# A change to a kernel

A Trainium2 kernel in raw Bass. Each change is traced through the code before it is run; then its result is given, and at the end why.

## The inputs

From the reference program:

~~~python
D_MODEL = 1024
BATCH = 1
SEQ = 512
DEPTH = 1
HEAD_DIM = 64
MIX_WIDTH = D_MODEL
A_WIDTH = MIX_WIDTH // 2
B_WIDTH = MIX_WIDTH - A_WIDTH
A_HEADS = A_WIDTH // HEAD_DIM
B_HEADS = B_WIDTH // (2 * HEAD_DIM)
DIL_PATTERNS = ((128, 1), (512, 4), (2048, 16))
BAND_BLOCK = 128
Q_BLOCK = 128
N_EXPERTS = 32
TOP_K = 4
D_FF = D_MODEL
SWIGLU_LIMIT = 7.0
SWIGLU_ALPHA = 1.702
MOE_BLOCK = 128
RMS_EPS = 1e-6
ATTN_SCALE = HEAD_DIM ** -0.5
IN_SIZES = (A_WIDTH, A_WIDTH, A_WIDTH, B_WIDTH, B_WIDTH, B_WIDTH)
IN_WIDTH = sum(IN_SIZES)
IN_SPLITS = tuple(int(v) for v in np.cumsum(IN_SIZES)[:-1])
CHUNK = 64
EPS = 1e-6
SSM_WIDTH = 512
SSM_GROUP = 16
SSM_GROUPS = SSM_WIDTH // SSM_GROUP
SSM_STATE = 64
DT_MIN = 1e-3
DT_MAX = 1e-1
ATT_HEADS = 8
HEAD_DIM_2 = 128
ATT_WIDTH = ATT_HEADS * HEAD_DIM_2
N_BRANCHES = 2
IN_COLS = SSM_WIDTH + 3 * ATT_WIDTH + ATT_HEADS + N_BRANCHES * D_MODEL
PEER_HEADS = 8
PEER_KEYS = 128
PEER_EXPERTS = PEER_KEYS * PEER_KEYS
PEER_QUERY = 256
def setup_inputs(seed=0):
    out = dict(first_inputs(seed))
    for name, value in second_inputs(seed + 1).items():
        if name != "x":
            out[name + "_2"] = value
    return out
def setup_inputs(seed=0):
    import zlib
    import numpy as np
    out = dict(_drawn_inputs(seed))
    spreads = {}
    factors = {'norm1_g': 2.876,
     'a_q_norm_g': 8.0,
     'a_k_norm_g': 8.0,
     'b_q_norm_g': 5.492,
     'b_k_norm_g': 4.921,
     'lambda_q1': 8.0,
     'lambda_q2': 3.049,
     'diff_norm_g': 4.054,
     'b_router': 4.961,
     'b_gate_up': 8.0,
     'b_down': 8.0,
     'mix_norm_g_2': 6.57,
     'ssm_a_re_2': 64.0,
     'ssm_a_im_2': 37.848,
     'ssm_log_step_2': 38.888,
     'ssm_b_re_2': 51.016,
     'ssm_b_im_2': 50.744,
     'ssm_c_re_2': 49.728,
     'ssm_c_im_2': 51.296,
     'q_norm_g_2': 8.0,
     'k_norm_g_2': 8.0,
     'ffn_norm_g_2': 25.499}
    for name, (base, spread) in spreads.items():
        noise = np.random.default_rng([zlib.crc32(name.encode()), seed]).standard_normal(out[name].shape)
        drawn = base * np.exp(spread * noise) if base else spread * noise
        out[name] = jnp.asarray(drawn.astype(out[name].dtype))
    for name, factor in factors.items():
        out[name] = (out[name] * factor).astype(out[name].dtype)
    return out
~~~

## The kernel

This version passes the check below. Parts that the changes do not touch are left out, as marked.

~~~python
import math
from contextlib import ExitStack
import numpy as np
import concourse.bass as bass
from concourse import mybir
F32 = mybir.dt.float32
BF16 = mybir.dt.bfloat16
F32R = mybir.dt.float32r
I32 = mybir.dt.int32
U32 = mybir.dt.uint32
ALU = mybir.AluOpType
ACT = mybir.ActivationFunctionType
AX = mybir.AxisListType
ds = bass.ds
P = 128
SEQ = 512
TT = SEQ // P
D = 1024
KT = D // P
CH = 512
EPS = 1e-6
# ... lines 22 to 24 left out
NE, TOPK = 32, 4
DFF = 1024
NBLK = (SEQ * TOPK + NE * (P - 1)) // P + 1
SWIGLU_LIMIT, SWIGLU_ALPHA = 7.0, 1.702
SSM_G, SSM_H, SSM_N = 32, 16, 64
PAIRS, PW, SUB = SSM_G // 2, 2 * SSM_H, 4
FH, FHD = 8, 128
# ... lines 32 to 36 left out
        self.sem, self.n, self.i, self.per = sem, 0, None, 0
    def on(self, eng):
        self.eng = eng
        return self
# ... lines 41 to 43 left out
        at = self.n if self.i is None else self.base + self.i * self.per + (self.n - self.base)
        wait(self.eng, self.sem, at)
    def go(self, ins):
        ins.then_inc(self.sem, 1)
        self.n += 1
    def loop(self, i, per):
        self.i, self.per, self.base = i, per, self.n
# ... lines 51 to 58 left out
def emit(nc, t, out, ctx):
    era = []
    def sem(name):
        stack = ctx.enter_context(ExitStack())
        s = stack.enter_context(nc.semaphore(name))
        era.append((stack, s))
        return s
# ... lines 66 to 74 left out
    def sb(stack, name, shape, dt=F32):
        return stack.enter_context(nc.sbuf_tensor(name, shape, dt))
    ps = ctx.enter_context(nc.psum_tensor("ps", [P, 8, CH], F32))
    dve_steps, act_steps, pool_steps = Steps(sem("dve_steps")), Steps(sem("act_steps")), Steps(sem("pool_steps"))
    s_sc, s_ga, s_yg = sem("slots_scattered"), sem("expert_rows_here"), [sem(f"y_rows{k}") for k in range(TT * TOPK)]
    era.clear()
    x_sb = sb(ctx, "x_sb", [P, TT, D])
    ident = sb(ctx, "ident", [P, P])
    ones = sb(ctx, "ones", [P, P])
    tri_before = sb(ctx, "tri_before", [P, P])
    tri_upto = sb(ctx, "tri_upto", [P, P])
    iota_row = sb(ctx, "iota_row", [P, P])
    small = sb(ctx, "small", [P, 64])
    mag_sub = sb(ctx, "mag_sub", [P, PAIRS])
    d_b, d_c, d_turn = (nc.dram_tensor(f"ssm_{x}", [4, P, 1024], F32, kind="Internal").ap() for x in ("b", "c", "turn"))
    y_rows = nc.dram_tensor("y_rows", [NBLK * P, D], F32, kind="Internal").ap()
# ... lines 91 to 175 left out
    def turn(pe, src, s_done, s_taken, kt=KT, banks=(4, 5), at=0, ready=None):
# ... lines 177 to 184 left out
    def turned(act, dst, s_done, s_taken, kt=KT, banks=(4, 5), at=0):
# ... lines 186 to 188 left out
    def turned_high(act, dst, s_done, s_high, kt=KT):
# ... lines 190 to 192 left out
    def turned_low(dve, dst, s_high, s_taken, kt=KT):
# ... lines 194 to 201 left out
    def inverse_root(dve, mean, root, tmp, s_root):
        dve.wait_ge(*s_root)
        dve_steps(dve.reciprocal(root, root))
        dve_steps(dve.tensor_tensor(tmp, root, root, ALU.mult))
        dve_steps(dve.tensor_tensor(tmp, tmp, mean, ALU.mult))
        dve_steps(dve.tensor_scalar(tmp, tmp, -0.5, 1.5, ALU.mult, ALU.add))
        dve_steps(dve.tensor_tensor(mean, root, tmp, ALU.mult))
    def attend(block, name, heads, per, dv, dims, source, scale_of, gain_col, bias_of, make_bias, v_of, o_dst, tens):
        qkn, qT, kT, S, PT, nmin, den = (tens[k] for k in ("qkn", "qT", "kT", "S", "PT", "nmin", "den"))
        RS, RP, RB = 5, 3, 3
# ... lines 212 to 214 left out
        s_nq, s_nk, s_tq, s_tk, s_q, s_k, s_sc, s_s, s_p, s_pt, s_pte, s_pv, s_o = (
            sem(f"{name}_{x}") for x in ("q_normed", "k_normed", "q_turned", "k_turned", "q_here", "k_here", "scores", "shifted", "probs",
                                         "probs_turned", "probs_t_here", "values", "heads"))
# ... lines 218 to 358 left out
    mod = sb(first, "mod", [P, 6 * D])
# ... lines 360 to 372 left out
    stage = ExitStack()
    RING = 3
    BANKS_A = 4
# ... lines 376 to 398 left out
    with nc.Block() as block:
        @block.gpsimd
        def _(pool):
# ... lines 402 to 410 left out
            pool.iota(iota_row[:, :], [[1, P]], base=0, channel_multiplier=0,
                      allow_small_or_imprecise_dtypes=True).then_inc(s_const, 1)
            pool.iota(negdist[:, :], [[1, SEQ]], base=-(SEQ - P), channel_multiplier=-1,
                      allow_small_or_imprecise_dtypes=True).then_inc(s_const, 1)
# ... lines 415 to 628 left out
        def _(pe):
            pe.wait_ge(s_sig, 2)
            for n in range(12):
# ... lines 632 to 634 left out
                for k in range(KT):
                    mm = pe.matmul(ps[:, n % BANKS_A, :], c_rep[:, k, :], wbuf[n % RING][:, k * CH:(k + 1) * CH],
                                   start=(k == 0), stop=(k == KT - 1))
                mm.then_inc(s_mm_a, 1)
                if n == 3:
                    for b in range(8):
# ... lines 641 to 643 left out
                        for x in range(4):
                            pair, c = divmod(4 * b + x, 2)
                            tr = pe.transpose(ps[:, 4 + b % 2, x * P:(x + 1) * P],
                                              b_pow[:, c, pair, :, :].rearrange("p s w -> p (s w)"), ident[:, :])
                        tr.then_inc(s_lbt, 1)
                if n == 6:
                    pe.wait_ge(s_el, 2)
                    pe.wait_ge(s_blh, 8)
                    for b in range(4):
                        for x in range(4):
                            pair = 4 * b + x
                            for c in range(2):
                                mm = pe.matmul(ps[0:PW, 4 + b, x * P:(x + 1) * P], bc_in[:, 0, pair, c, :],
# ... lines 657 to 660 left out
    rms = small[:, 8:12]
    root, tmp = small[:, 12:16], small[:, 16:20]
    def norm_block(name, block, gain, g_src, scale_at, shift_at, hh, hTT, gemm=None, evac=None, weights_moving=True, next_loads=None,
                   keep=None):
        s_ss, s_sq, s_root, s_g, s_h, s_tp, s_tpe, s_tph = (
            sem(f"{name}_{x}") for x in ("sums", "mean", "root", "gain", "h", "turned", "taken", "turned_high"))
# ... lines 667 to 728 left out
    stage = ExitStack()
    hT = [sb(stage, f"hT_{x}", [P, KT, SEQ], F32R) for x in ("high", "low")]
    gain = sb(stage, "gain", [P, D])
# ... lines 732 to 736 left out
    stage = ExitStack()
# ... lines 738 to 747 left out
    tens = dict(qkn=sb(stage, "qkn", [P, 2, 2, TT, P]), qT=sb(stage, "qT", [P, 3, SEQ]), kT=sb(stage, "kT", [P, 3, 2, SEQ]),
                S=sb(stage, "S", [P, 5, SEQ]), PT=sb(stage, "PT", [P, 3, TT, P]), nmin=sb(stage, "nmin", [P, 10]),
# ... lines 750 to 799 left out
        at = kinds[2 * (n // 4) + c] + n % 4 * P
# ... lines 801 to 808 left out
        at = 2 * SEQ + i * HD if i < 8 else 5 * SEQ + (i - 8) // 2 * 2 * HD
# ... lines 810 to 828 left out
    with nc.Block() as block:
# ... lines 830 to 842 left out
        def _(dve):
# ... lines 844 to 849 left out
            mean = small[:, 24:40]
# ... lines 851 to 856 left out
            for m in range(TT):
                dve_steps(dve.tensor_tensor(ob_out[:, m, :, :], ob_out[:, m, :, :],
                                            mean[:, 4 * m:4 * m + 4].unsqueeze(2).to_broadcast([P, 4, P]), ALU.mult))
                dve_steps(dve.tensor_tensor(ob_out[:, m, :, :], ob_out[:, m, :, :],
                                            diff_g.unsqueeze(1).to_broadcast([P, 4, P]), ALU.mult))
    stage.close()
    def out_projection(name, src, w, gate_at, prepare=None, ready=None):
        stage = ExitStack()
        srcT = [sb(stage, f"{name}T_{x}", [P, KT, SEQ], F32R) for x in ("high", "low")]
        scr = sb(stage, f"{name}_scr", [P, CH])
        gemm = Gemm(stage, name, [(1, CH, lambda n: w[0, :, :]), (1, CH, lambda n: w[1, :, :])])
        s_tp, s_tpe, s_tph = (sem(f"{name}_{x}") for x in ("turned", "taken", "turned_high"))
        with nc.Block() as block:
# ... lines 870 to 878 left out
            def _(pe):
                turn(pe, lambda m, k: src[:, m, k * P:(k + 1) * P], s_tp, s_tpe, ready=ready)
                pe.wait_ge(s_tpe, KT)
                gemm.products(pe, lambda c, k, m: srcT[c][:, k, m * P:(m + 1) * P])
            @block.vector
            def _(dve):
                def add(n, i, m, bank):
                    xs = x_sb[:, m, n * CH:(n + 1) * CH]
                    if gate_at is None:
                        dve.tensor_tensor(xs, bank, xs, ALU.add).then_inc(gemm.s_bank, 1)
                    else:
                        dve_steps(dve.tensor_tensor(scr[:, :], bank, mod[:, gate_at + n * CH:gate_at + (n + 1) * CH], ALU.mult))
                        dve.sem_inc(gemm.s_bank, 1)
                        dve_steps(dve.tensor_tensor(xs, xs, scr[:, :], ALU.add))
                dve_steps.on(dve)
                if prepare is not None:
                    prepare(dve)
                turned_low(dve, srcT, s_tph, s_tpe)
                gemm.first(dve, gemm.low)
                gemm.split(dve, gemm.low, add)
        stage.close()
    out_projection("mix", o_mix, t["w_out"], 2 * D)
    att.close()
    moe = ExitStack()
    gate = sb(moe, "gate", [P, TT, TOPK])
    gate_all = sb(moe, "gate_all", [P, TT, NE])
    dest_i = sb(moe, "dest_i", [P, TOPK, TT], I32)
    slot_ids = sb(moe, "slot_ids", [P, NBLK + 1], I32)
# ... lines 907 to 920 stand in the diff
    top_v = sb(route, "top_v", [P, TT, 8])
    top_i = sb(route, "top_i", [P, TT, 8], U32)
    top_f = sb(route, "top_f", [P, TT, TOPK])
    gsum = sb(route, "gsum", [P, TT])
    onehot = sb(route, "onehot", [P, TOPK, TT, NE])
    rtmp4 = sb(route, "rtmp4", [P, TT, NE])
    chosen = sb(route, "chosen", [P, TT, NE])
    count = sb(route, "count", [P, NE])
    nblocks = sb(route, "nblocks", [P, NE])
    ends = sb(route, "ends", [P, NE])
# ... lines 931 to 975 stand in the diff
                    pe.matmul(ps[:, 1, m * NE:(m + 1) * NE], (tri_before if n == m else ones)[:, :], chosen[:, n, :],
                              start=(n == 0), stop=(n == m))
# ... lines 978 to 1055 stand in the diff
    sg = sb(stage, "sg", [P, CH])
    um = sb(stage, "um", [P, CH])
# ... lines 1058 to 1071 stand in the diff
            def gather(j):
                pool.wait_ge(s_xt, j * 2 + 2)
                pool.tensor_copy(cur[:, :], slot_ids[:, ds(j, 1)]).then_inc(s_cur, 1)
                pool.wait_ge(s_cur, 1)
                pool.sem_clear(s_cur)
# ... lines 1077 to 1083 stand in the diff
            pool.wait_ge(s_rowf, 3)
            used = pool.value_load(used_i[0:1, 0:1], min_val=1, max_val=NBLK - 1)
            with pool.Fori(0, NBLK - 1) as j:
                with pool.If(j < used):
                    gather(j + 1)
        @block.sync
# ... lines 1090 to 1107 stand in the diff
                    for n in range(AHEAD, UNITS):
                        load(j, e, n)
                    e = sp.value_load(blk_i[0:1, ds(j + 1, 1)], min_val=0, max_val=NE - 1)
                    for n in range(AHEAD):
                        load(j + 1, e, n)
        @block.tensor
        def _(pe):
            def turn_rows(j):
                pe.wait_ge(s_ga, (j + 1) * 16)
                for half in range(2):
                    for n in range(4):
                        k = half * 4 + n
                        tr = pe.transpose(ps[:, half, n * P:(n + 1) * P], xe[:, k * P:(k + 1) * P], ident[:, :])
# ... lines 1121 to 1127 stand in the diff
                    def unit(n, bank, lhs, half, first, last, between=None):
                        pe.wait_ge(s_wl, j * UNITS + (RAW + n + 1))
                        for k in range(4):
                            if between is not None and k == 2:
                                between()
                            tile = slice(k * P, (k + 1) * P)
                            mm = three(pe, ps[:, bank, :], lhs[0][:, half, tile], lhs[1][:, half, tile],
                                       w_hi[:, n % SPLIT, k * CH:(k + 1) * CH], w_lo[:, n % SPLIT, k * CH:(k + 1) * CH],
                                       first and k == 0, last and k == 3)
                        return mm
                    def gate_up(c):
                        bank = halves[c]
                        unit(2 * c, bank, (xT_hi, xT_lo), 0, True, False).then_inc(s_used, 1)
                        unit(2 * c + 1, bank, (xT_hi, xT_lo), 1, False, False)
                        if c == 0:
                            pe.wait_ge(s_pick, j + 1)
                        pe.matmul(ps[:, bank, :], pick[:, :], b_part[:, bank * CH:(bank + 1) * CH],
                                  start=False, stop=True).then_inc(s_used, 1)
                    def turn_hidden(half):
                        pe.wait_ge(s_act, j * 2 + half + 2)
                        for n in range(4):
                            tr = pe.transpose(ps[:, 4 + half, n * P:(n + 1) * P], hid[:, half, n * P:(n + 1) * P],
                                              ident[:, :])
                        tr.then_inc(s_at, 1)
                    def down(half):
                        pe.wait_ge(s_hl, j * 2 + half + 1)
                        for c in range(2):
                            if half == 0:
                                pe.wait_ge(s_y, j * 2 + c + 1)
                            between = (lambda: turn_hidden(1)) if half == 0 and c == 1 else None
                            unit(8 + 2 * half + c, 6 + c, (hidT_hi, hidT_lo), half, half == 0, half == 1, between).then_inc(s_used, 1)
                    pe.wait_ge(s_xl, j * 2 + 2)
# ... lines 1160 to 1168 left out
        def _(act):
            def high(j, n):
                act.wait_ge(s_raw[n % RAW], (j * 2 + (n // RAW + 1)) * 16)
                act.wait_ge(s_used, j * UNITS + n + 1)
                act.activation(w_hi[:, n % SPLIT, :], w_raw[:, n % RAW, :], ACT.Copy).then_inc(s_wh, 1)
            def rows_high(j):
                for half in range(2):
                    act.wait_ge(s_xt, j * 2 + 2 + half + 1)
# ... lines 1177 to 1182 left out
            def store_before(j):
# ... lines 1184 to 1187 left out
                act.wait_ge(s_y, j * 2 + 2)
                act.dma_start(y_rows[ds((j - 1) * P, P), :], y_sb[:, :]).then_inc(s_st, 16)
            def sigmoid(j, half):
                act.wait_ge(s_gm, j * 2 + half + 1)
                act.activation(sg[:, :], gm[:, :], ACT.Sigmoid, scale=SWIGLU_ALPHA).then_inc(s_sg, 1)
            def hidden_high(j, half):
                act.wait_ge(s_at, j * 2 + half + 1)
                act.activation(hidT_hi[:, half, :], ps[:, 4 + half, :], ACT.Copy).then_inc(s_hh, 1)
            def body(j, first):
                high(j, 3)
                high(j, 4)
                sigmoid(j, 0)
# ... lines 1200 to 1206 left out
                sigmoid(j, 1)
# ... lines 1208 to 1210 left out
                hidden_high(j, 1)
                high(j + 1, 0)
                rows_high(j + 1)
                high(j + 1, 1)
                high(j + 1, 2)
            body(0, True)
            used = act.value_load(used_i[0:1, 0:1], min_val=1, max_val=NBLK - 1)
            with act.Fori(1, NBLK) as j:
                with act.If(j < used):
                    body(j, False)
            store_before(used)
            act.wait_ge(s_st, used * 16 + 16)
            act.sem_inc(s_done, 1)
        @block.vector
        def _(dve):
            def low(j, n):
                dve.wait_ge(s_wh, j * UNITS + n + 1)
                dve.tensor_tensor(w_lo[:, n % SPLIT, :], w_raw[:, n % RAW, :], w_hi[:, n % SPLIT, :].bitcast(F32),
                                  ALU.subtract).then_inc(s_wl, 1)
            def rows_low(j):
                for half in range(2):
                    dve.wait_ge(s_xh, j * 2 + half + 1)
                    dve.tensor_tensor(xT_lo[:, half, :], ps[:, half, :], xT_hi[:, half, :].bitcast(F32),
                                      ALU.subtract).then_inc(s_xl, 1)
            dve_steps.on(dve)
# ... lines 1236 to 1249 stand in the diff
                with dve.If(j < used):
                    def clamp_gate(half):
                        dve.wait_ge(s_act, j * 2 + half + 1)
                        dve.wait_ge(s_used, j * UNITS + (SPLIT + 4 * half + 2))
                        dve.tensor_scalar(gm[:, :], ps[:, half, :], SWIGLU_LIMIT, None, ALU.min).then_inc(s_gm, 1)
                    def gate_times_sigmoid(half):
                        dve.wait_ge(s_sg, j * 2 + half + 1)
                        dve.tensor_tensor(gm[:, :], gm[:, :], sg[:, :], ALU.mult).then_inc(s_es, 1)
                    def hidden(half):
                        dve.wait_ge(s_used, j * UNITS + (SPLIT + 4 * half + 4))
                        dve.tensor_scalar(um[:, :], ps[:, 2 + half, :], SWIGLU_LIMIT, -SWIGLU_LIMIT, ALU.min,
                                          ALU.max).then_inc(s_es, 1)
                        dve.wait_ge(s_es, j * 4 + half * 2 + 2)
                        dve.scalar_tensor_tensor(out=hid[:, half, :], in0=um[:, :], scalar=1.0, in1=gm[:, :],
                                                 op0=ALU.add, op1=ALU.mult).then_inc(s_act, 1)
                    def hidden_low(half):
                        dve.wait_ge(s_hh, j * 2 + half + 1)
                        dve.tensor_tensor(hidT_lo[:, half, :], ps[:, 4 + half, :], hidT_hi[:, half, :].bitcast(F32),
                                          ALU.subtract).then_inc(s_hl, 1)
                    dve.tensor_scalar(pick[:, :], row_f[0:96, :].to_broadcast([96, P]), blk_f[0:96, ds(j, 1)], None,
                                      ALU.is_equal).then_inc(s_pick, 1)
                    low(j, 3)
                    clamp_gate(0)
                    low(j, 4)
                    gate_times_sigmoid(0)
                    low(j, 5)
                    hidden(0)
# ... lines 1277 to 1283 left out
                    hidden(1)
# ... lines 1285 to 1292 left out
    stage = ExitStack()
    yk = sb(stage, "yk", [P, TT * TOPK, D])
    acc = sb(stage, "acc", [P, D])
    b_dn = sb(stage, "b_dn", [NE, D])
    gT = sb(stage, "gT", [NE, SEQ])
    s_bd2, s_gt, s_gte, s_bias = (sem(f"combine_{x}") for x in ("bias_here", "gates_turned", "gates_here", "bias"))
    with nc.Block() as block:
# ... lines 1300 to 1310 left out
        def _(pe):
            for m in range(TT):
                tr = pe.transpose(ps[0:NE, 7, m * P:(m + 1) * P], gate_all[:, m, :], ident[:, :])
# ... lines 1314 to 1316 left out
            for m in range(TT):
                for c in range(2):
                    mm = pe.matmul(ps[:, 2 * m + c, :], gT[:, m * P:(m + 1) * P], b_dn[:, c * CH:(c + 1) * CH],
# ... lines 1320 to 1348 left out
    stage = ExitStack()
    h3T = [sb(stage, f"h3T_{x}", [P, KT, SEQ], F32R) for x in ("high", "low")]
    gain3 = sb(stage, "gain3", [P, D])
    DEEP, UK = 3, 2
    w_raw = sb(stage, "win_raw", [P, DEEP, UK * CH])
# ... lines 1354 to 1369 left out
    for at, kind in enumerate(CHUNKS):
        src = (t["w_ug_2"][0, :, :] if kind == "u" else t["w_f_2"] if kind == "f" else t["w_ug_2"][at - 1, :, :] if kind == "g" else
# ... lines 1372 to 1380 left out
        sem(f"norm3_{x}") for x in ("sums", "mean", "root", "gain", "h", "turned", "taken", "turned_high"))
    s_wld = [sem(f"win_ld{s}") for s in range(DEEP)]
    s_high, s_low, s_used, s_mm, s_bank = (sem(f"win_{x}") for x in ("split_high", "split_low", "used", "mm", "bank"))
    s_tb, s_tt, s_tc = ([sem(f"ssm_{x}_table{s}") for s in range(2)] for x in ("b", "turn", "c"))
    s_u, s_uh, s_v, s_vu, s_z, s_y, s_yh, s_yt, s_yhi, s_ylo, s_gl = (
# ... lines 1386 to 1397 left out
    with nc.Block() as block:
        @block.sync
        def _(sp):
            sp.dma_start(gain3[:, :], t["mix_norm_g_2"].partition_broadcast(P)).then_inc(s_g, 16)
            for x in range(NU):
                if x >= DEEP:
                    sp.wait_ge(s_low, x - DEEP + 1)
                src = units[x][2]
# ... lines 1406 to 1425 left out
        def _(pe):
            def unit(x):
                at, kind, _, ks, width, head, tail = units[x]
# ... lines 1429 to 1432 left out
                for m in range(4):
                    if head and at:
                        pe.wait_ge(s_bank, 4 * (at - 1) + m + 1)
                    for n, k in enumerate(ks):
# ... lines 1437 to 1443 left out
                        mm = three(pe, ps[:, m, 0:width], *l, *r, head and n == 0, tail and k == ks[-1])
# ... lines 1445 to 1448 left out
            def turn_u():
                pe.wait_ge(s_bank, 4)
                for q in range(4):
                    for j in range(4):
                        tr = pe.transpose(ps[:, 4 + q, j * P:(j + 1) * P],
                                          u_rows[:, 4 * q + j, :, :].rearrange("p s w -> p (s w)"), ident[:, :])
                    tr.then_inc(s_u, 1)
            def inputs(q):
# ... lines 1457 to 1460 left out
                for c in range(2):
                    for j in range(4):
                        mm = pe.matmul(ps[:, 4 + c, j * P:(j + 1) * P], tab_b[:, q % 2, j, c, :], u_sub[:, 4 * q + j, :],
                                       start=True, stop=True)
                mm.then_inc(s_v, 1)
            def outputs(q):
# ... lines 1467 to 1470 left out
                for j in range(4):
                    to = ps[:, 6, j * P:(j + 1) * P]
                    pe.matmul(to, u_sub[:, 4 * q + j, :], tab_l[:, q % 2, j, :], start=True, stop=False)
                    for c in range(2):
                        mm = pe.matmul(to, zst[:, q % 2, c, j, 0:P], tab_c[:, q % 2, j, c, :], start=False, stop=c == 1)
                mm.then_inc(s_y, 1)
            def turn_y(q):
# ... lines 1478 to 1480 left out
                for s in range(SUB):
                    tr = pe.transpose(ps[:, 7, s * P:(s + 1) * P], y_rows2[:, s, q * P:(q + 1) * P], ident[:, :])
# ... lines 1483 to 1648 left out
        sem(f"forget_{x}") for x in ("inputs", "consts", "abs", "logs", "cum", "cum_f", "turned", "cum_here", "bias", "bias_here",
                                     "squared", "reduced", "roots", "first"))
    with nc.Block() as block:
# ... lines 1652 to 1712 left out
        def _(pe):
            pe.wait_ge(s_fl, 1)
            for m in range(TT):
                for n in range(m + 1):
                    mm = pe.matmul(ps[:, 0, m * FH:(m + 1) * FH], (tri_upto if n == m else ones)[:, :], f_log[:, n, :],
# ... lines 1718 to 1720 left out
            for m in range(TT):
                tr = pe.transpose(ps[0:FH, 1, m * P:(m + 1) * P], cum_f[:, m, :], ident[:, :])
# ... lines 1723 to 1730 left out
    stage = ExitStack()
    bias_d = sb(stage, "bias_d", [P, 2, TT, P])
    tens = dict(qkn=sb(stage, "fqkn", [P, 2, 2, TT, P]), qT=sb(stage, "fqT", [P, 3, SEQ]), kT=sb(stage, "fkT", [P, 3, 1, SEQ]),
                S=sb(stage, "fS", [P, 5, SEQ]), PT=sb(stage, "fPT", [P, 3, TT, P]), nmin=sb(stage, "fnmin", [P, 10]),
# ... lines 1735 to 1760 left out
    DENSE = (TT - 1) * P
    selT = sb(peer, "selT", [P, 2, 5, P])
    h4_s = sb(peer, "h4_s", [P, D])
    NG = P // GROUP
# ... lines 1765 to 1781 left out
    stage = ExitStack()
# ... lines 1783 to 1790 left out
    stage = ExitStack()
# ... lines 1792 to 1830 left out
    s_hi, s_lo, s_used, s_pa, s_gelu, s_hot, s_dist, s_hota, s_hotp, s_gb, s_gt2, s_gst = (
        sem(f"peer_{x}") for x in ("high", "low", "split_used", "dots", "gelu", "one_hots", "distances", "gated_hots", "pool_hots", "gate_products",
                                   "gates_spread", "gates_stored"))
    s_ast = [sem(f"peer_act_stored{s}") for s in range(NA)]
    s_gin, s_ain = ([sem(f"peer_{x}{s}") for s in range(2)] for x in ("gates_here", "act_here"))
    s_wf, s_wh, s_wl, s_po, s_add, s_outd, s_xb = (
        sem(f"peer_{x}") for x in ("weights", "weights_high", "weights_low", "outputs", "added", "stored", "x_back"))
# ... lines 1838 to 1858 left out
    plan, count, at = [[] for _ in range(2 * NG)], [0] * TT, 0
# ... lines 1860 to 1869 left out
    left, at = 2 * SEL, 0
# ... lines 1871 to 1873 left out
        at, left = at + c, left - c
    assert left == 0
    exp_at, sel_at, scores_at, count = {}, {}, {}, [0] * TT
    for n in range(NG):
        for kind, x, c in plan[n]:
# ... lines 1879 to 1888 left out
    places = [((), (3,), (2, 6), (1, 4, 7))[len(rounds)] for rounds in rounds_in]
# ... lines 1890 to 1916 left out
            def gather(g):
                if g == 0:
                    pool.wait_ge(s_xr, 16)
                    pool.wait_ge(s_sel, SPARSE + 1)
                if g == MIDDLE_AT:
                    pool.wait_ge(s_scr, 4 * TT)
                    pool.wait_ge(s_sel, TT)
                if g == LATE_AT:
                    pool.wait_ge(s_gst, 16 * HALVES)
                if before_of[g] >= 0:
                    pool.wait_ge(s_rd, before_of[g] + 1)
                k = g % SEL
                pool.indirect_dma_start(homes[home_of[g]], None, u_table if g < SEL else v_table,
                                        bass.IndirectOffsetOnAxis(ap=row_id[:, k:k + 1], axis=0)).then_inc(s_row[home_of[g]], 16)
# ... lines 1931 to 1939 left out
            def load(n):
                if n >= 2:
                    sp.wait_ge(s_lo, n - 1)
                sp.dma_start(uv_raw[:, n % 2, :], uv_source(n)).then_inc(s_uv[n % 2], 16)
# ... lines 1944 to 2339 left out
~~~

## The check

Each version is built for the chip and then run in the instruction-level simulator with its race detector on. The run must end, and the outputs must be finite and agree with the reference within bounds. A version can fail by a data race, a semaphore race, a deadlock, NaN or inf, wrong values, a read of memory that it has not written, or a refusal by the build. The simulator fills memory that was never written with NaN and refuses most reads of bytes that still belong to an earlier tile.

## Change 1, to the kernel above

~~~diff
--- before.py
+++ after.py
@@ -907,14 +907,25 @@
     blk_f = sb(moe, "blk_f", [P, NBLK])
     blk_i = sb(moe, "blk_i", [P, NBLK], I32)
     used_i = sb(moe, "used_i", [P, 1], I32)
+    HW = KT // 2 * CH
+    RAW, SPLIT, AHEAD, UNITS = 6, 3, 3, 12
+    w_raw = sb(moe, "w_raw", [P, RAW, HW])
+    b_f = sb(moe, "b_f", [96, 2 * DFF])
+    b_part = sb(moe, "b_part", [96, 2 * DFF], BF16)
+    cur = sb(moe, "cur", [P, 1], I32)
+    xe = sb(moe, "xe", [P, D])
     h_rows = nc.dram_tensor("h_rows", [SEQ, D], F32, kind="Internal").ap()
-    slot_rows = nc.dram_tensor("slot_rows", [P * NBLK, 1], I32, kind="Internal").ap()
+    s_raw = [sem(f"expert_w{r}") for r in range(RAW)]
+    s_bl, s_xt, s_cur = sem("expert_bias_here"), sem("expert_x_turned"), sem("expert_cur")
+    halves = (0, 2, 1, 3)
+    def expert_unit(e, n):
+        if n < 8:
+            return t["w_gate_up"][e, halves[n // 2], :, (n % 2) * HW:(n % 2 + 1) * HW]
+        return t["w_down"][e, n % 2, :, (n // 2 - 4) * HW:(n // 2 - 3) * HW]
     route = ExitStack()
     gain2 = sb(route, "gain2", [P, D])
     h2 = sb(route, "h2", [P, TT, D])
     h2T = sb(route, "h2T", [P, KT, SEQ])
-    with nc.Block() as block:
-        norm_block("norm2", block, gain2, t["norm2_g"], 4 * D, 3 * D, h2, h2T)
     wr = sb(route, "wr", [P, KT * NE])
     br = sb(route, "br", [P, NE])
     logits = sb(route, "logits", [P, TT, NE])
@@ -931,45 +942,65 @@
     starts = sb(route, "starts", [P, NE])
     slot_f = sb(route, "slot_f", [P, TT, NE])
     dest_f = sb(route, "dest_f", [P, TOPK, TT])
-    place_i = sb(route, "place_i", [P, TOPK, TT], I32)
-    place_j = sb(route, "place_j", [P, TOPK, TT], I32)
-    token_i = sb(route, "token_i", [P, TT], I32)
-    zero_i = sb(route, "zero_i", [P, NBLK], I32)
+    place_i = sb(route, "place_i", [P, 2, TOPK, TT], I32)
+    place_f = sb(route, "place_f", [P, 2, TOPK, TT])
+    token_f = sb(route, "token_f", [P, TT])
+    hot_place = sb(route, "hot_place", [P, TOPK, TT, P])
+    hot_block = sb(route, "hot_block", [P, TOPK, TT, NBLK])
     past = sb(route, "past", [P, NBLK, NE])
-    s_rin, s_hst, s_lg, s_gd, s_ge, s_ch, s_pos, s_pl, s_tok, s_zero, s_ids, s_tz = (
-        sem(f"route_{x}") for x in ("inputs", "h_stored", "logits", "gate_diff", "gate_exp", "chosen", "positions", "places",
-                                    "token_ids", "zeroed", "slots_here", "zeros"))
+    s_rin, s_hst, s_lg, s_gd, s_ge, s_ch, s_pos, s_tok, s_ids, s_slots, s_blk, s_hots = (
+        sem(f"route_{x}") for x in ("inputs", "h_stored", "logits", "gate_diff", "gate_exp", "chosen", "positions",
+                                    "token_ids", "slots_here", "slots_counted", "blocks_here", "place_hots"))
+    s_n2g, s_n2ss, s_n2sq, s_n2r, s_n2h, s_n2t, s_n2e = (
+        sem(f"norm2_{x}") for x in ("gain", "sums", "mean", "root", "h", "turned", "taken"))
     with nc.Block() as block:
         @block.sync
         def _(sp):
+            sp.dma_start(gain2[:, :], t["norm2_g"].partition_broadcast(P)).then_inc(s_n2g, 16)
             sp.dma_start(wr[:, :], t["w_router"]).then_inc(s_rin, 16)
             sp.dma_start(br[:, :], t["b_router"].partition_broadcast(P)).then_inc(s_rin, 16)
+            for q in range(3):
+                sp.dma_start(b_f[32 * q:32 * q + 32, :], t["b_gate_up"]).then_inc(s_bl, 16)
+            sp.wait_ge(s_n2h, TT)
             sp.dma_start(h_rows.rearrange("(m p) d -> p m d", p=P), h2[:, :, :]).then_inc(s_hst, 16)
-            sp.wait_ge(s_tz, 1)
-            sp.dma_start(slot_rows.rearrange("(p j) o -> p (j o)", p=P), zero_i[:, :]).then_inc(s_zero, 16)
-            sp.wait_ge(s_hst, 16)
-            sp.wait_ge(s_sc, 16 * TOPK * TT)
-            sp.dma_start(slot_ids[:, 0:NBLK], slot_rows.rearrange("(p j) o -> p (j o)", p=P)).then_inc(s_ids, 16)
-            sp.wait_ge(s_ids, 16)
+            sp.wait_ge(s_blk, 1)
+            e = sp.value_load(blk_i[0:1, 0:1], min_val=0, max_val=NE - 1)
+            for n in range(AHEAD):
+                sp.dma_start(w_raw[:, n, :], expert_unit(e, n)).then_inc(s_raw[n], 16)
         @block.gpsimd
         def _(pool):
-            pool.memset(zero_i[:, :], 0).then_inc(s_tz, 1)
-            pool.iota(token_i[:, :], [[P, TT]], base=0, channel_multiplier=1).then_inc(s_tok, 1)
-            pool.wait_ge(s_tok, 1)
-            pool.wait_ge(s_zero, 16)
-            pool.wait_ge(s_pl, 1)
-            for k in range(TOPK):
-                for m in range(TT):
-                    pool.indirect_dma_start(slot_rows, bass.IndirectOffsetOnAxis(ap=place_i[:, k, m:m + 1], axis=0),
-                                            token_i[:, m:m + 1], None).then_inc(s_sc, 16)
+            pool.iota(token_f[:, :], [[P, TT]], base=0, channel_multiplier=1, allow_small_or_imprecise_dtypes=True)\
+                .then_inc(s_tok, 1)
+            pool.wait_ge(s_hst, 16)
+            pool.wait_ge(s_slots, 1)
+            pool.tensor_copy(cur[:, :], slot_ids[:, 0:1]).then_inc(s_cur, 1)
+            pool.wait_ge(s_cur, 1)
+            pool.sem_clear(s_cur)
+            pool.indirect_dma_start(xe[:, :], None, h_rows,
+                                    bass.IndirectOffsetOnAxis(ap=cur[:, :], axis=0)).then_inc(s_ga, 16)
         @block.tensor
         def _(pe):
-            pe.wait_ge(s_rin, 32)
+            def logits_of(m):
+                pe.wait_ge(s_n2e, 2 * m + 2)
+                for k in range(KT):
+                    mm = pe.matmul(ps[:, (0, 3, 6, 7)[m], 0:NE], h2T[:, k, m * P:(m + 1) * P], wr[:, k * NE:(k + 1) * NE],
+                                   start=(k == 0), stop=(k == KT - 1))
+                mm.then_inc(s_lg, 1)
             for m in range(TT):
-                for k in range(KT):
-                    mm = pe.matmul(ps[:, 0, m * NE:(m + 1) * NE], h2T[:, k, m * P:(m + 1) * P], wr[:, k * NE:(k + 1) * NE],
-                                   start=(k == 0), stop=(k == KT - 1))
-            mm.then_inc(s_lg, 1)
+                pe.wait_ge(s_n2h, m + 1)
+                for half in range(2):
+                    n = 2 * m + half
+                    if n >= 2:
+                        pe.wait_ge(s_n2e, n - 1)
+                    for x in range(4):
+                        k = 4 * half + x
+                        tr = pe.transpose(ps[:, 4 + n % 2, x * P:(x + 1) * P], h2[:, m, k * P:(k + 1) * P], ident[:, :])
+                    tr.then_inc(s_n2t, 1)
+                if m == 0:
+                    pe.wait_ge(s_rin, 32)
+                else:
+                    logits_of(m - 1)
+            logits_of(TT - 1)
             pe.wait_ge(s_ch, 1)
             for m in range(TT):
                 for n in range(m + 1):
@@ -978,78 +1009,119 @@
             for n in range(TT):
                 mm = pe.matmul(ps[:, 1, TT * NE:(TT + 1) * NE], ones[:, :], chosen[:, n, :], start=(n == 0), stop=(n == TT - 1))
             mm.then_inc(s_pos, 1)
+            for k in range(TOPK):
+                pe.wait_ge(s_hots, k + 1)
+                for m in range(TT):
+                    mm = pe.matmul(ps[:, 2, 0:NBLK], hot_place[:, k, m, :], hot_block[:, k, m, :],
+                                   start=(k == 0 and m == 0), stop=(k == TOPK - 1 and m == TT - 1))
+            mm.then_inc(s_ids, 1)
         @block.scalar
         def _(act):
+            act_steps.on(act)
+            for m in range(2):
+                act_steps(act.activation(h2[:, m, :], x_sb[:, m, :], ACT.Square, accum_out=rms[:, m:m + 1]))
+            act.sem_inc(s_n2ss, 1)
+            act.wait_ge(s_n2sq, 1)
+            act.activation(root, rms, ACT.Sqrt).then_inc(s_n2r, 1)
+            for n in range(2 * TT):
+                m, half = divmod(n, 2)
+                act.wait_ge(s_n2t, n + 1)
+                act.activation(h2T[:, 4 * half:4 * half + 4, m * P:(m + 1) * P],
+                               ps[:, 4 + n % 2, :].rearrange("p (k n) -> p k n", k=4), ACT.Copy).then_inc(s_n2e, 1)
             act.wait_ge(s_gd, 1)
             act.activation(gate[:, :, :], gate[:, :, :], ACT.Exp).then_inc(s_ge, 1)
         @block.vector
         def _(dve):
-            dve_steps.on(dve)
-            dve.wait_ge(s_lg, 1)
-            dve_steps(dve.tensor_tensor(logits[:, :, :], ps[:, 0, 0:TT * NE].rearrange("p (m e) -> p m e", e=NE),
-                                        br[:, :].unsqueeze(1).to_broadcast([P, TT, NE]), ALU.add))
+            st = dve_steps.on(dve)
+            for m in range(2, TT):
+                st.go(dve.scalar_tensor_tensor(out=h2[:, m, :], in0=x_sb[:, m, :], scalar=1.0, in1=x_sb[:, m, :], op0=ALU.mult,
+                                               op1=ALU.mult, accum_out=rms[:, m:m + 1]))
+            dve.wait_ge(s_n2g, 16)
+            st(dve.scalar_tensor_tensor(out=gain2[:, :], in0=mod[:, 4 * D:5 * D], scalar=1.0, in1=gain2[:, :], op0=ALU.add,
+                                        op1=ALU.mult))
+            dve.wait_ge(s_n2ss, 1)
+            st(dve.tensor_scalar(rms, rms, 1.0 / D, EPS, ALU.mult, ALU.add))
+            dve.sem_inc(s_n2sq, 1)
+            inverse_root(dve, rms, root, tmp, (s_n2r, 1))
             for m in range(TT):
-                dve_steps(dve.max(top_v[:, m, :], logits[:, m, :]))
-                dve_steps(dve.max_index(top_i[:, m, :], top_v[:, m, :], logits[:, m, :]))
-            dve_steps(dve.tensor_tensor(gate[:, :, :], top_v[:, :, 0:TOPK], top_v[:, :, 0:1].to_broadcast([P, TT, TOPK]),
-                                        ALU.subtract))
+                st(dve.scalar_tensor_tensor(out=h2[:, m, :], in0=x_sb[:, m, :], scalar=rms[:, m:m + 1], in1=gain2[:, :],
+                                            op0=ALU.mult, op1=ALU.mult))
+                st(dve.tensor_tensor(h2[:, m, :], h2[:, m, :], mod[:, 3 * D:4 * D], ALU.add))
+                dve.sem_inc(s_n2h, 1)
+            dve.wait_ge(s_rin, 32)
+            for m in range(TT):
+                dve.wait_ge(s_lg, m + 1)
+                st(dve.tensor_tensor(logits[:, m, :], ps[:, (0, 3, 6, 7)[m], 0:NE], br[:, :], ALU.add))
+                st(dve.max(top_v[:, m, :], logits[:, m, :]))
+                st.go(dve.max_index(top_i[:, m, :], top_v[:, m, :], logits[:, m, :]))
+            st(dve.tensor_tensor(gate[:, :, :], top_v[:, :, 0:TOPK], top_v[:, :, 0:1].to_broadcast([P, TT, TOPK]),
+                                 ALU.subtract))
             dve.sem_inc(s_gd, 1)
-            dve_steps(dve.tensor_copy(top_f[:, :, :], top_i[:, :, 0:TOPK]))
+            st(dve.tensor_copy(top_f[:, :, :], top_i[:, :, 0:TOPK]))
             for k in range(TOPK):
-                dve_steps(dve.tensor_tensor(onehot[:, k, :, :], iota_row[:, 0:NE].unsqueeze(1).to_broadcast([P, TT, NE]),
-                                            top_f[:, :, k:k + 1].to_broadcast([P, TT, NE]), ALU.is_equal))
-            dve_steps(dve.tensor_tensor(chosen[:, :, :], onehot[:, 0, :, :], onehot[:, 1, :, :], ALU.add))
-            dve_steps(dve.tensor_tensor(chosen[:, :, :], chosen[:, :, :], onehot[:, 2, :, :], ALU.add))
-            dve.tensor_tensor(chosen[:, :, :], chosen[:, :, :], onehot[:, 3, :, :], ALU.add).then_inc(s_ch, 1)
+                st.go(dve.tensor_tensor(onehot[:, k, :, :], iota_row[:, 0:NE].unsqueeze(1).to_broadcast([P, TT, NE]),
+                                        top_f[:, :, k:k + 1].to_broadcast([P, TT, NE]), ALU.is_equal))
+            dve.wait_ge(st.sem, st.n)
+            st.go(dve.tensor_tensor(chosen[:, :, :], onehot[:, 0, :, :], onehot[:, 1, :, :], ALU.add))
+            st(dve.tensor_tensor(rtmp4[:, :, :], onehot[:, 2, :, :], onehot[:, 3, :, :], ALU.add))
+            dve.tensor_tensor(chosen[:, :, :], chosen[:, :, :], rtmp4[:, :, :], ALU.add).then_inc(s_ch, 1)
             dve.wait_ge(s_ge, 1)
-            dve_steps(dve.tensor_reduce(gsum[:, :], gate[:, :, :], AX.X, ALU.add))
-            dve_steps(dve.reciprocal(gsum[:, :], gsum[:, :]))
-            dve_steps(dve.tensor_tensor(gate[:, :, :], gate[:, :, :], gsum[:, :].unsqueeze(2).to_broadcast([P, TT, TOPK]),
-                                        ALU.mult))
+            st(dve.tensor_reduce(gsum[:, :], gate[:, :, :], AX.X, ALU.add))
+            st(dve.reciprocal(gsum[:, :], gsum[:, :]))
+            st(dve.tensor_tensor(gate[:, :, :], gate[:, :, :], gsum[:, :].unsqueeze(2).to_broadcast([P, TT, TOPK]), ALU.mult))
+            dve.wait_ge(s_ch, 1)
             for k in range(TOPK):
                 dst = gate_all if k == 0 else rtmp4
-                dve_steps(dve.tensor_tensor(dst[:, :, :], onehot[:, k, :, :], gate[:, :, k:k + 1].to_broadcast([P, TT, NE]),
-                                            ALU.mult))
+                st(dve.tensor_tensor(dst[:, :, :], onehot[:, k, :, :], gate[:, :, k:k + 1].to_broadcast([P, TT, NE]), ALU.mult))
                 if k:
-                    dve_steps(dve.tensor_tensor(gate_all[:, :, :], gate_all[:, :, :], rtmp4[:, :, :], ALU.add))
+                    st(dve.tensor_tensor(gate_all[:, :, :], gate_all[:, :, :], rtmp4[:, :, :], ALU.add))
             dve.wait_ge(s_pos, 1)
-            dve_steps(dve.tensor_copy(count[:, :], ps[:, 1, TT * NE:(TT + 1) * NE]))
-            dve_steps(dve.tensor_scalar(nblocks[:, :], count[:, :], 0.0, None, ALU.is_gt))
+            st(dve.tensor_copy(count[:, :], ps[:, 1, TT * NE:(TT + 1) * NE]))
+            st(dve.tensor_scalar(nblocks[:, :], count[:, :], 0.0, None, ALU.is_gt))
             for n in range(1, TT):
-                dve_steps(dve.tensor_scalar(starts[:, :], count[:, :], float(n * P), None, ALU.is_gt))
-                dve_steps(dve.tensor_tensor(nblocks[:, :], nblocks[:, :], starts[:, :], ALU.add))
-            dve_steps(dve.tensor_tensor_scan(ends[:, :], ones[:, 0:NE], nblocks[:, :], 0.0, ALU.mult, ALU.add))
-            dve_steps(dve.tensor_tensor(starts[:, :], ends[:, :], nblocks[:, :], ALU.subtract))
-            dve_steps(dve.tensor_scalar(starts[:, :], starts[:, :], float(P), None, ALU.mult))
-            dve_steps(dve.tensor_tensor(slot_f[:, :, :], ps[:, 1, 0:TT * NE].rearrange("p (m e) -> p m e", e=NE),
-                                        starts[:, :].unsqueeze(1).to_broadcast([P, TT, NE]), ALU.add))
+                st(dve.scalar_tensor_tensor(out=nblocks[:, :], in0=count[:, :], scalar=float(n * P), in1=nblocks[:, :],
+                                            op0=ALU.is_gt, op1=ALU.add))
+            st(dve.tensor_tensor_scan(ends[:, :], ones[:, 0:NE], nblocks[:, :], 0.0, ALU.mult, ALU.add))
+            st(dve.tensor_tensor(starts[:, :], ends[:, :], nblocks[:, :], ALU.subtract))
+            st(dve.tensor_scalar(starts[:, :], starts[:, :], float(P), None, ALU.mult))
+            st(dve.tensor_tensor(slot_f[:, :, :], ps[:, 1, 0:TT * NE].rearrange("p (m e) -> p m e", e=NE),
+                                 starts[:, :].unsqueeze(1).to_broadcast([P, TT, NE]), ALU.add))
+            spots = past[:, 0:TOPK * TT, :].rearrange("p (k m) e -> p k m e", k=TOPK)
+            st(dve.tensor_tensor(spots, onehot[:, :, :, :], slot_f[:, :, :].unsqueeze(1).to_broadcast([P, TOPK, TT, NE]), ALU.mult))
+            st(dve.tensor_reduce(dest_f[:, :, :], spots, AX.X, ALU.add))
+            st(dve.tensor_copy(dest_i[:, :, :], dest_f[:, :, :]))
+            st.go(dve.tensor_scalar(place_i[:, 1, :, :], dest_i[:, :, :], 7, None, ALU.arith_shift_right))
+            st(dve.tensor_scalar(place_i[:, 0, :, :], dest_i[:, :, :], P - 1, None, ALU.bitwise_and))
+            st(dve.tensor_copy(place_f[:, :, :, :], place_i[:, :, :, :]))
+            st(dve.tensor_tensor(hot_block[:, :, :, :],
+                                 iota_row[:, 0:NBLK].unsqueeze(1).unsqueeze(1).to_broadcast([P, TOPK, TT, NBLK]),
+                                 place_f[:, 1, :, :].unsqueeze(3).to_broadcast([P, TOPK, TT, NBLK]), ALU.is_equal))
+            dve.wait_ge(s_tok, 1)
+            st(dve.tensor_tensor(hot_block[:, :, :, :], hot_block[:, :, :, :],
+                                 token_f[:, :].unsqueeze(1).unsqueeze(3).to_broadcast([P, TOPK, TT, NBLK]), ALU.mult))
             for k in range(TOPK):
-                dve_steps(dve.tensor_tensor(rtmp4[:, :, :], onehot[:, k, :, :], slot_f[:, :, :], ALU.mult))
-                dve_steps(dve.tensor_reduce(dest_f[:, k, :], rtmp4[:, :, :], AX.X, ALU.add))
-            dve_steps(dve.tensor_copy(dest_i[:, :, :], dest_f[:, :, :]))
-            dve_steps(dve.tensor_scalar(place_j[:, :, :], dest_i[:, :, :], 7, None, ALU.arith_shift_right))
-            dve_steps(dve.tensor_scalar(place_i[:, :, :], dest_i[:, :, :], P - 1, None, ALU.bitwise_and))
-            dve_steps(dve.tensor_scalar(place_i[:, :, :], place_i[:, :, :], float(NBLK), None, ALU.mult))
-            dve_steps(dve.tensor_tensor(place_i[:, :, :], place_i[:, :, :], place_j[:, :, :], ALU.add))
-            dve.sem_inc(s_pl, 1)
-            dve_steps(dve.tensor_tensor(past[:, :, :], iota_row[:, 0:NBLK].unsqueeze(2).to_broadcast([P, NBLK, NE]),
-                                        ends[:, :].unsqueeze(1).to_broadcast([P, NBLK, NE]), ALU.is_ge))
-            dve_steps(dve.tensor_reduce(blk_f[:, :], past[:, :, :], AX.X, ALU.add))
-            dve_steps(dve.tensor_scalar(blk_f[:, :], blk_f[:, :], float(NE - 1), None, ALU.min))
-            dve_steps(dve.tensor_copy(blk_i[:, :], blk_f[:, :]))
-            dve_steps(dve.tensor_copy(used_i[:, :], ends[:, NE - 1:NE]))
+                dve.tensor_tensor(hot_place[:, k, :, :], iota_row[:, :].unsqueeze(1).to_broadcast([P, TT, P]),
+                                  place_f[:, 0, k, :].unsqueeze(2).to_broadcast([P, TT, P]), ALU.is_equal).then_inc(s_hots, 1)
+            st(dve.tensor_tensor(past[:, :, :], iota_row[:, 0:NBLK].unsqueeze(2).to_broadcast([P, NBLK, NE]),
+                                 ends[:, :].unsqueeze(1).to_broadcast([P, NBLK, NE]), ALU.is_ge))
+            dve.wait_ge(s_ids, 1)
+            dve.tensor_copy(slot_ids[:, 0:NBLK], ps[:, 2, 0:NBLK]).then_inc(s_slots, 1)
+            st(dve.tensor_reduce(blk_f[:, :], past[:, :, :], AX.X, ALU.add))
+            st(dve.tensor_scalar(blk_f[:, :], blk_f[:, :], float(NE - 1), None, ALU.min))
+            st(dve.tensor_copy(blk_i[:, :], blk_f[:, :]))
+            dve.sem_inc(s_blk, 1)
+            st.go(dve.tensor_copy(used_i[:, :], ends[:, NE - 1:NE]))
+            dve.wait_ge(s_bl, 48)
+            st(dve.tensor_copy(b_part[:, :], b_f[:, :]))
+            for at in (32, 64):
+                for lo in range(at, 96, 32):
+                    st(dve.tensor_tensor(b_f[lo:lo + 32, :], b_f[lo:lo + 32, :], b_part[lo:lo + 32, :], ALU.subtract))
+                    st(dve.tensor_copy(b_part[lo:lo + 32, :], b_f[lo:lo + 32, :]))
     route.close()
     stage = ExitStack()
-    HW = KT // 2 * CH
-    RAW, SPLIT, AHEAD, UNITS = 6, 3, 3, 12
-    w_raw = sb(stage, "w_raw", [P, RAW, HW])
     w_hi, w_lo = (sb(stage, f"w_{x}", [P, SPLIT, HW], F32R) for x in ("high", "low"))
-    b_f = sb(stage, "b_f", [96, 2 * DFF])
-    b_part = sb(stage, "b_part", [96, 2 * DFF], BF16)
     row_f = sb(stage, "row_f", [P, 1])
     pick = sb(stage, "pick", [96, P], BF16)
-    cur = sb(stage, "cur", [P, 1], I32)
-    xe = sb(stage, "xe", [P, D])
     sb(stage, "room_xT", [P, 432])
     xT_hi, xT_lo = (sb(stage, f"xT_{x}", [P, 2, 4 * P], F32R) for x in ("high", "low"))
     gm = sb(stage, "gm", [P, CH])
@@ -1058,14 +1130,11 @@
     hid = sb(stage, "hid", [P, 2, CH])
     hidT_hi, hidT_lo = (sb(stage, f"hidT_{x}", [P, 2, 4 * P], F32R) for x in ("high", "low"))
     y_sb = sb(stage, "y_sb", [P, D])
-    s_raw = [sem(f"expert_w{r}") for r in range(RAW)]
     s_st, s_done = sem("y_stored"), sem("all_y_stored")
-    (s_bl, s_bp, s_wh, s_wl, s_used, s_xt, s_xh, s_xl, s_gm, s_sg, s_act, s_at, s_hh, s_hl, s_y, s_pick, s_rowf,
-     s_cur, s_es) = (sem(f"expert_{x}") for x in (
-         "bias_here", "bias_parts", "w_high", "w_low", "w_used", "x_turned", "x_high", "x_low",
-         "gate_clamped", "sigmoid", "hidden", "hid_turned", "hid_high", "hid_low", "y_here", "picked", "row_ids", "cur",
-         "steps"))
-    halves = (0, 2, 1, 3)
+    (s_wh, s_wl, s_used, s_xh, s_xl, s_gm, s_sg, s_act, s_at, s_hh, s_hl, s_y, s_pick, s_rowf, s_es) = (
+        sem(f"expert_{x}") for x in (
+            "w_high", "w_low", "w_used", "x_high", "x_low", "gate_clamped", "sigmoid", "hidden", "hid_turned", "hid_high",
+            "hid_low", "y_here", "picked", "row_ids", "steps"))
     with nc.Block() as block:
         @block.gpsimd
         def _(pool):
@@ -1077,7 +1146,6 @@
                 pool.indirect_dma_start(xe[:, :], None, h_rows,
                                         bass.IndirectOffsetOnAxis(ap=cur[:, :], axis=0)).then_inc(s_ga, 16)
             pool.sem_inc(s_xt, 2)
-            gather(0)
             for q in range(3):
                 pool.iota(row_f[32 * q:32 * q + 32, :], [[1, 1]], base=0, channel_multiplier=1,
                           allow_small_or_imprecise_dtypes=True).then_inc(s_rowf, 1)
@@ -1090,18 +1158,9 @@
         def _(sp):
             def load(j, e, n):
                 sp.wait_ge(s_wl, j * UNITS + n + 1)
-                if n < 8:
-                    src = t["w_gate_up"][e, halves[n // 2], :, (n % 2) * HW:(n % 2 + 1) * HW]
-                else:
-                    src = t["w_down"][e, n % 2, :, (n // 2 - 4) * HW:(n // 2 - 3) * HW]
-                sp.dma_start(w_raw[:, n % RAW, :], src).then_inc(s_raw[n % RAW], 16)
+                sp.dma_start(w_raw[:, n % RAW, :], expert_unit(e, n)).then_inc(s_raw[n % RAW], 16)
             sp.sem_inc(s_wl, RAW)
             used = sp.value_load(used_i[0:1, 0:1], min_val=1, max_val=NBLK - 1)
-            e = sp.value_load(blk_i[0:1, 0:1], min_val=0, max_val=NE - 1)
-            for n in range(AHEAD):
-                load(0, e, n)
-            for q in range(3):
-                sp.dma_start(b_f[32 * q:32 * q + 32, :], t["b_gate_up"]).then_inc(s_bl, 16)
             with sp.Fori(0, NBLK - 1) as j:
                 with sp.If(j < used):
                     e = sp.value_load(blk_i[0:1, ds(j, 1)], min_val=0, max_val=NE - 1)
@@ -1121,7 +1180,6 @@
                     tr.then_inc(s_xt, 1)
             pe.sem_inc(s_used, SPLIT)
             turn_rows(0)
-            pe.wait_ge(s_bp, 1)
             used = pe.value_load(used_i[0:1, 0:1], min_val=1, max_val=NBLK - 1)
             with pe.Fori(0, NBLK - 1) as j:
                 with pe.If(j < used):
@@ -1236,14 +1294,7 @@
             for n in range(AHEAD):
                 low(0, n)
             rows_low(0)
-            dve.wait_ge(s_bl, 48)
             dve.wait_ge(s_rowf, 3)
-            dve_steps(dve.tensor_copy(b_part[:, :], b_f[:, :]))
-            for at in (32, 64):
-                for lo in range(at, 96, 32):
-                    dve_steps(dve.tensor_tensor(b_f[lo:lo + 32, :], b_f[lo:lo + 32, :], b_part[lo:lo + 32, :], ALU.subtract))
-                    dve_steps(dve.tensor_copy(b_part[lo:lo + 32, :], b_f[lo:lo + 32, :]))
-            dve.sem_inc(s_bp, 1)
             dve.sem_inc(s_act, 1)
             used = dve.value_load(used_i[0:1, 0:1], min_val=1, max_val=NBLK - 1)
             with dve.Fori(0, NBLK - 1) as j:
~~~

### Trace

1. Hunks in order.
 - Hunk 1: moves `w_raw`, `b_f`, `b_part`, `cur`, `xe` and `s_raw`, `s_bl`, `s_xt`, `s_cur`, `halves` ahead of routing, adds `expert_unit`, drops `slot_rows` and the `norm_block("norm2", ...)` call.
 - Hunk 2: new `place_i`, `place_f`, `token_f`, `hot_place`, `hot_block`; an inlined norm2; SP preloads three weight units; Pool gathers `xe` for block 0; PE uses banks 4/5 for turns and (0,3,6,7) for logits.
 - Hunk 3: slot ids by matmul in bank 2; the DVE routing chain is rewritten; bias splitting moves here.
 - Hunks 4 to 8: the expert stage loses those allocations, `gather(0)`, the first loads, `s_bp` and the bias split.

2. Names and counts. The routing tuple has 12 targets and 12 strings; norm2 has 7 and 7; the expert tuple has 15 and 15. `s_bp` disappears at its increment and at its wait together. `s_pl`, `s_zero` and `s_tz` likewise lose both sides. `s_sc` keeps a declaration only; no printed wait on it remains outside `attend`'s own local name.

3. Space. HW = 4*512 = 2048, so `w_raw` is 6*2048*4 = 49152 B, with `b_f` 8192, `b_part` 4096 and `xe` 4096: about 65.5 KB. Route holds `gain2` 4096, `h2` and `h2T` 32768, `hot_place` 8192, `hot_block` 16*48*4 = 3072, `past` 6144, `onehot` 2048 and small ones, about 60 KB. With `mod` 24576, `x_sb` 16384 and the constants the sum is about 170 KB, far below 208 KiB. The expert stage holds the same bytes as before, moved outward.

4. Norm2 sums. ACT squares m=0,1 into `h2[:, m]` with `rms` columns 0,1, each through `act_steps`, then `sem_inc(s_n2ss)`. DVE does m=2,3 with `st.go`; does anything read columns 2,3 early? The `st(...)` on `gain2` counts both, so its wait covers them. `dve.wait_ge(s_n2ss, 1)` precedes the `rms` update. ACT's Sqrt waits `s_n2sq`; DVE overwrites `rms` only after `s_n2r` in `inverse_root`. The scratch in `h2[:, 0:2]` is overwritten after `s_n2ss`. `gain2` is loaded before use by the wait for 16.

5. Turns. PE n=0,1 need `s_n2h >= 1` and write banks 4 and 5. n=2 rewrites bank 4 after `s_n2e >= 1`, which is the copy of n=0. n=7 rewrites bank 5 after `s_n2e >= 6`, the copy of n=5. `logits_of(m)` waits `2*m + 2`, so both halves of h2T's column block are there: at m=0, 2; at m=3, 8. ACT and PE never meet in one bank. The logits go to banks 0, 3, 6, 7; DVE reads bank 0 after `s_lg >= 1` while PE writes bank 3 or 4/5. No shared bank appears here, which the collision rule of the Trainium skill's PSUM page would punish.

6. Could this cycle? DVE makes all four `s_n2h` increments without waiting on PE, up to the last logits PE waits only on those, on ACT's copies and on `s_rin`, and ACT reaches `s_gd` after the eighth copy. DVE's `s_gd` needs `s_lg >= 4`, which PE gives. Nothing closes a loop.

7. Top-k and chosen. `max_index` uses `st.go`, but the following `st` waits it. The four onehots are followed by `dve.wait_ge(st.sem, st.n)`. `chosen` = 0+1 and `rtmp4` = 2+3 are both covered by the `st` on the latter. The last add signals `s_ch` only; its read of `rtmp4` against the later write of `rtmp4` at k=1 is closed by `dve.wait_ge(s_ch, 1)`. ACT's Exp on `gate` is bracketed by `s_gd` and `s_ge`.

8. Positions. `nblocks` = (count > n*128) + nblocks equals the old pair of instructions. `spots` is `past[:, 0:16, :]` with NBLK = (2048+4064)//128+1 = 48, so it fits; it is read by the reduce under `st` before `past` is rewritten. `dest_f` [P,4,4] matches the reduce of [P,4,4,32].

9. Slot ids. A destination d gives p = d & 127 and block d >> 7. `hot_place` is [token, p] as stationary and `hot_block` is [token, j] times token id, so bank 2 gets `slot_ids[p, j]` = token. The old place was p*48 + j, the same layout. Each slot has one token at most; empty ones sum to 0, as the zero fill gave. Values up to 511 are exact. The first matmul has start, the last (k=3, m=3) has stop, and no other group uses bank 2. Patterns have at most three free dims; `token_f` broadcast is k step 0, m step 1, j step 0. Operands are fp32 in SBUF, and the integer shift and mask keep their old operands.

10. Order around it. `hot_block` is finished under `st` before the first `s_hots`. PE waits k+1 before group k, and nothing rewrites `hot_place`. DVE waits `s_ids` before reading bank 2 and writing `slot_ids`; Pool waits `s_slots` and then copies column 0. Pool also waits `s_hst`, and SP stored `h2` after `s_n2h >= 4`, so the gather reads landed rows. That `s_hst` wait also ends the DMA's reading of `h2` before `route.close()`.

11. Transfers issued before the block end and used after it: `w_raw` slots 0..2 and `xe` are in `moe`, so no route buffer lies under them. Their consumers wait: `high(0, n)` for `s_raw[n] >= 16`, `turn_rows(0)` for `s_ga >= 16`. `cur` is next written after `s_xt >= 4`, which needs PE's turns after `s_ga`. `blk_i` is covered by `s_blk`. `used_i` is covered by the next `st` and the block end.

12. Counts that lost an ordering. `pool.sem_inc(s_xt, 2)` formerly preceded gather(0), hence PE's increments. Now PE may add its 2 first. Can a wait pass wrongly? ACT waits 3 and 4, Pool 4. Without Pool's 2 the value cannot exceed 2, because `turn_rows(1)` needs gather(1). Value 3 needs Pool's 2 and PE's first. The waits still mean what they meant.

13. Likewise `sp.sem_inc(s_wl, RAW)` is now unordered with `low(0, 0..2)`. DVE alone reaches 3, as `low(0, 3)` needs SP's load. PE's first wait is 0+6+0+1 = 7, requiring SP's 6 and DVE's first. SP's load of n=3 waits 4, after its own 6; n=6 would wait 7, meaning slot 0 was split. Any smaller wait in left-out lines cannot be judged. The looser order is a residual risk under a strict semaphore checker, but no printed threshold has two minimal sets.

14. Bias. `b_f` is loaded under `s_bl >= 48`, split in order under `st`, and PE reads `b_part` only in the next block. `row_f` is still covered by `dve.wait_ge(s_rowf, 3)` before `pick`. `s_cur` is incremented, awaited and cleared on Pool alone, starting the next block at 0.

15. Weighing. No certain fault was found. The riskiest new access is the early block-0 gather into `xe`, closed by `pool.wait_ge(s_hst, 16)`, `s_slots` and PE's `s_ga` wait. The main doubt is the unordered `sem_inc` on `s_xt` and `s_wl`. The forecast is a pass.

Verdict before the run: it passes the check (chance of passing: 75 in 100).

### Result

The version passed the check.

## Why change 1 passed

A near version failed with a data race:

~~~text
PsumBankConflict: PSUM bank conflict (core 0): DVE READ(ps) and the earlier PE WRITE(ps) both use PSUM bank 0, partitions 0-31, and nothing orders them: the earlier instruction is PE instruction #1478 and engine DVE is only synchronized with PE instructions through #1464.
Prior Instruction I-3396 :  PE Matmult out=[dt.float32@ps_set+32:[[4096, 128], [1, 32]]] in=[dt.float32@wr_set+160:[[256, 128], [1, 32]], dt.float32@h2T_set+2688:[[4096, 128], [1, 128]]] start_tensor_calc=False stop_tensor_calc=False tile_size=(128, 128) tile_position=(0, 0) 
[cut]
~~~

From that version to this one:

~~~diff
--- before.py
+++ after.py
@@ -984,5 +984,5 @@
                 pe.wait_ge(s_n2e, 2 * m + 2)
                 for k in range(KT):
-                    mm = pe.matmul(ps[:, 0, m * NE:(m + 1) * NE], h2T[:, k, m * P:(m + 1) * P], wr[:, k * NE:(k + 1) * NE],
+                    mm = pe.matmul(ps[:, (0, 3, 6, 7)[m], 0:NE], h2T[:, k, m * P:(m + 1) * P], wr[:, k * NE:(k + 1) * NE],
                                    start=(k == 0), stop=(k == KT - 1))
                 mm.then_inc(s_lg, 1)
@@ -1052,5 +1052,5 @@
             for m in range(TT):
                 dve.wait_ge(s_lg, m + 1)
-                st(dve.tensor_tensor(logits[:, m, :], ps[:, 0, m * NE:(m + 1) * NE], br[:, :], ALU.add))
+                st(dve.tensor_tensor(logits[:, m, :], ps[:, (0, 3, 6, 7)[m], 0:NE], br[:, :], ALU.add))
                 st(dve.max(top_v[:, m, :], logits[:, m, :]))
                 st.go(dve.max_index(top_i[:, m, :], top_v[:, m, :], logits[:, m, :]))
~~~

The easiest place to break is the new interleaving of router products and top-k. After `logits_of(0)`, DVE passes `dve.wait_ge(s_lg, m + 1)` at 1 and reads PSUM while PE goes on to `logits_of(1)`, with no wait on that read. What keeps this right is `(0, 3, 6, 7)[m]`, used by both the matmul output and the DVE read: each token block has its own bank. The turns use banks 4 and 5, drained by ACT under `s_n2e`, and the later groups use banks 1 and 2.

The near version kept all four logit blocks in bank 0 at `m * NE`. Its message names a PE write at `ps_set+32` with `h2T_set+2688` and `wr_set+160`. These are m = 1, k = 5 (5·512 + 128; 5·32). The DVE read, likely that of m = 0, was synchronized only through PE instruction #1464, while the write is #1478. The columns are disjoint, but the checker works by bank and partitions. The Trainium skill's PSUM page gives the same rule: different engines on one bank and quadrant at once collide, disjoint columns included. The old code issued all four blocks before one `s_lg` increment, so DVE read only after every write.

On a chip. No chip run of this version is shown, and a pass in the simulator leaves that open.

The trace in hindsight. The forecast was right. Step 5 decided it: it lists the logit banks, follows PE past the DVE read and finds no shared bank. Step 15 nevertheless ranked the `xe` gather as riskiest, not this overlap.

Step 1 is false in "Hunks 4 to 8: the expert stage loses those allocations": `w_raw`, `b_f`, `b_part`, `cur` and `xe` leave that stage in hunk 3.

Step 4 is false in "DVE overwrites `rms` only after `s_n2r`": the `tensor_scalar` with `1.0 / D` already overwrites it before `s_n2sq`, ordered by `dve.wait_ge(s_n2ss, 1)`.

Step 13 left waits in left-out lines unjudged. The pass settles, for the checker, the doubt about the unordered `sem_inc` on `s_xt` and `s_wl`.

To carry over. When a single semaphore increment after several PSUM groups is split into one per group, check that the bank the other engine now reads is not the bank the next group writes; disjoint columns do not separate them.
